# A change to a kernel

A Trainium2 kernel in raw Bass. Each change is traced through the code before it is run; then its result is given, and at the end why.

## The inputs

From the reference program:

~~~python
D_MODEL = 1024
BATCH = 1
SEQ = 256
DEPTH = 2
PLE_DIM = 256
EPS = 1e-6
N_ATTN_HEADS = 8
N_BUCKETS = 32
MAX_DISTANCE = 128
SC_WIDTH = D_MODEL // 2
CONV_WIDTH = 3
SWA_HEADS = N_ATTN_HEADS
SWA_KV_HEADS = 2
SWA_HEAD_DIM = (D_MODEL // 2) // SWA_HEADS
SWA_WINDOW = 128
SWA_BLOCK = 128
SWA_Q_WIDTH = SWA_HEADS * SWA_HEAD_DIM
SWA_KV_WIDTH = SWA_KV_HEADS * SWA_HEAD_DIM
D_IN_EVEN = 3 * SC_WIDTH + SWA_Q_WIDTH + 2 * SWA_KV_WIDTH
MOBA_HEADS = N_ATTN_HEADS
MOBA_HEAD_DIM = D_MODEL // MOBA_HEADS
MOBA_BLOCK = 256
MOBA_TOPK = 3
MOBA_Q_CHUNK = 32
D_FF = ((8 * D_MODEL // 3 + 127) // 128) * 128
N_EXPERTS = 8
TOP_K = 2
D_FF_EXPERT = 7 * D_MODEL // 2
N_EVEN = (DEPTH + 1) // 2
N_ODD = DEPTH // 2
kernel_name = "hybrid_conv_swa_moba_moe_trunk"
_drawn_inputs = setup_inputs
def setup_inputs(seed: int = 0) -> dict:
    key = jax.random.key(seed)
    ks = iter(jax.random.split(key, 40))
    f32 = jnp.float32
    def dense(shape, fan_in):
        return jax.random.normal(next(ks), shape, f32) * (fan_in ** -0.5)
    def gain(shape):
        return 1.0 + 0.05 * jax.random.normal(next(ks), shape, f32)
    return {
        "x": jax.random.normal(next(ks), (BATCH, SEQ, D_MODEL), f32),
        "p": jax.random.normal(next(ks), (DEPTH, BATCH, SEQ, PLE_DIM), f32),
        "rel_bias": 0.5 * jax.random.normal(next(ks), (N_BUCKETS, N_ATTN_HEADS), f32),
        "final_norm": gain((D_MODEL,)),
        "e_norm_mix": gain((N_EVEN, D_MODEL)),
        "e_w_in": dense((N_EVEN, D_MODEL, D_IN_EVEN), D_MODEL),
        "e_conv_w": dense((N_EVEN, CONV_WIDTH, SC_WIDTH), CONV_WIDTH),
        "e_sinks": 0.5 * jax.random.normal(next(ks), (N_EVEN, SWA_HEADS), f32),
        "e_w_out": dense((N_EVEN, SC_WIDTH + SWA_Q_WIDTH, D_MODEL), SC_WIDTH + SWA_Q_WIDTH),
        "e_norm_ffn": gain((N_EVEN, D_MODEL)),
        "e_ffn_gate": dense((N_EVEN, D_MODEL, D_FF), D_MODEL),
        "e_ffn_up": dense((N_EVEN, D_MODEL, D_FF), D_MODEL),
        "e_ffn_down": dense((N_EVEN, D_FF, D_MODEL), D_FF),
        "e_norm_ple": gain((N_EVEN, D_MODEL)),
        "e_ple_gate": dense((N_EVEN, D_MODEL, D_MODEL), D_MODEL),
        "e_ple_proj": dense((N_EVEN, PLE_DIM, D_MODEL), PLE_DIM),
        "o_norm_mix": gain((N_ODD, D_MODEL)),
        "o_w_qkv": dense((N_ODD, D_MODEL, 3 * D_MODEL), D_MODEL),
        "o_w_o": dense((N_ODD, D_MODEL, D_MODEL), D_MODEL),
        "o_norm_ffn": gain((N_ODD, D_MODEL)),
        "o_router": dense((N_ODD, D_MODEL, N_EXPERTS), D_MODEL),
        "o_exp_gate": dense((N_ODD, N_EXPERTS, D_MODEL, D_FF_EXPERT), D_MODEL),
        "o_exp_up": dense((N_ODD, N_EXPERTS, D_MODEL, D_FF_EXPERT), D_MODEL),
        "o_exp_down": dense((N_ODD, N_EXPERTS, D_FF_EXPERT, D_MODEL), D_FF_EXPERT),
        "o_norm_ple": gain((N_ODD, D_MODEL)),
        "o_ple_gate": dense((N_ODD, D_MODEL, D_MODEL), D_MODEL),
        "o_ple_proj": dense((N_ODD, PLE_DIM, D_MODEL), PLE_DIM),
    }
def setup_inputs(seed=0):
    import zlib
    import numpy as np
    out = dict(_drawn_inputs(seed))
    spreads = {}
    factors = {'e_sinks': 4.742, 'o_norm_ple': 66.872, 'e_norm_ple': 3.262, 'o_norm_mix': 2.96}
    for name, (base, spread) in spreads.items():
        noise = np.random.default_rng([zlib.crc32(name.encode()), seed]).standard_normal(out[name].shape)
        drawn = base * np.exp(spread * noise) if base else spread * noise
        out[name] = jnp.asarray(drawn.astype(out[name].dtype))
    for name, factor in factors.items():
        out[name] = (out[name] * factor).astype(out[name].dtype)
    return out
~~~

## The kernel

This version passes the check below. Parts that the changes do not touch are left out, as marked.

~~~python
from contextlib import ExitStack
import numpy as np
import concourse.bass as bass
from concourse import mybir
F32 = mybir.dt.float32
F32R = mybir.dt.float32r
I32 = mybir.dt.int32
U32 = mybir.dt.uint32
ALU = mybir.AluOpType
ACT = mybir.ActivationFunctionType
AX = mybir.AxisListType.X
P = 128
SEQ, D, HEADS, BUCKETS, PLE = 256, 1024, 8, 32, 256
TT = SEQ // P
KC = D // P
EPS = 1e-6
HALF = 512
MASKED = -1e30
DIAGS = 3 * P
# ... lines 20 to 26 left out
CUT = 7 * P
UP = 2 * CUT
BLOCKS = D_FFE // UP
PARTS = CUT // P
# ... lines 31 to 33 left out
SMALL = P // 2
# ... lines 35 to 39 left out
TILE = 2048
RAW, HI, LO = 6, 4, 3
# ... lines 42 to 47 left out
PROJ1_T = OUT1_T + 4
MOE_T = PROJ1_T + 1
RING = (2, 3, 4, 5, 0, 1, 6, 7)
STEP_TILES = 48
SKIP = 8
DUO_TILES = STEP_TILES * BLOCKS
# ... lines 54 to 61 stand in the diff
assert all((MOE_T + i) % RAW == RING[i] for i in range(RAW))
C_IDENT, C_TRI, C_IOTA, C_ONES = 0, P, 2 * P, 3 * P
C_BEFORE = 4 * P
C_EIDX = C_BEFORE + EXPERTS * EXPERTS
# ... lines 66 to 91 left out
def trunk(nc, x, p, rel_bias, final_norm, e_norm_mix, e_w_in, e_conv_w, e_sinks, e_w_out,
# ... lines 93 to 101 left out
    with ExitStack() as ctx:
        def sb(name, shape, dt=F32):
            return ctx.enter_context(nc.sbuf_tensor(name, shape, dt))
        def sem(name):
            return ctx.enter_context(nc.semaphore(name))
        raw = sb("raw", [P, RAW, TILE])
        w_hi = sb("w_hi", [P, HI, TILE], F32R)
        w_lo = sb("w_lo", [P, LO, TILE], F32R)
        h = sb("h", [P, TT, D])
        xn = sb("xn", [P, TT, D])
        x_hi = sb("x_hi", [P, KC, SEQ], F32R)
# ... lines 113 to 120 stand in the diff
        ring = [raw[:, i] for i in range(RAW)] + [raw_6[:, :], raw_7[:, :]]
        r_raw = sb("r_raw", [P, KC, EXPERTS])
        r_hl = sb("r_hl", [P, KC, 2, EXPERTS], F32R)
        r_hi, r_lo = r_hl[:, :, 0], r_hl[:, :, 1]
        zeros_r = sb("zeros_r", [P, P], F32R)
        gainT = sb("gainT", [P, KC, 6])
        q_scale = sb("q_scale", [P, TT])
# ... lines 128 to 139 stand in the diff
        work = sb("work", [P, 6 * D])
        gain_rows = work[0:6, 0:D]
        rdiag = score[:, 0, 0:SEQ]
        hg = work[:, 4 * D:6 * D].rearrange("p (t n) -> p t n", t=TT)
        gated_up = work[:, 2 * HALF:3 * HALF]
        proj1 = bias[:, 0:6].rearrange("p h m -> p (h m)")[:, 0:2 * D].rearrange("p (b n) -> p b n", b=4)
        oh = work[0:BUCKETS + 1, 4224:4992]
        taps = work[0:3 * SC // P, 4992:5120]
        p_raw = work[:, 5 * D:6 * D].rearrange("p (l t n) -> p l t n", l=2, t=TT)
# ... lines 149 to 155 left out
        conv_a = work[:, 3712:4224].rearrange("p (j t) -> p j t", j=2)
        q1T = work[:, 0:2 * D].rearrange("p (j t) -> p j t", j=HEADS)
        k1T = work[:, 2 * D:4 * D].rearrange("p (j t) -> p j t", j=HEADS)
        v1 = work[:, 4 * D:6 * D].rearrange("p (t n) -> p t n", t=TT)
        hid = work[:, 0:UP]
        sig = work[:, 2 * D:4 * D].rearrange("p (b n) -> p b n", b=4)
        xg_sb = work[:, 4 * D:5 * D]
        zero_rows = work[:, 4 * D:5 * D]
# ... lines 164 to 176 stand in the diff
        gain = bias.rearrange("p h m -> p (h m)")[:, 2 * D:3 * D]
        route = work[:, 4 * D:5 * D]
        logitT = work[0:2 * EXPERTS, 5 * D:5 * D + SEQ]
        ffn_silu = work[:, 0:D].rearrange("p (t n) -> p t n", t=TT)
        ffn_hid = work[:, D:2 * D].rearrange("p (t n) -> p t n", t=TT)
        ffn_hi = [m_hi[:, 4 * i:4 * i + 4] for i in range(2)]
        ffn_lo = [m_lo[:, 4 * i:4 * i + 4] for i in range(2)]
        jobs = sb("jobs", [P, EXTRA + 1, 2, 2, TT])
# ... lines 185 to 195 left out
        R = lambda a, n: route[:, a:a + n]
# ... lines 197 to 206 left out
        before = cst[:, C_BEFORE:C_EIDX].rearrange("p (e f) -> p e f", e=E)
# ... lines 208 to 231 left out
        is_small = R(984, 8)
        banks = [ctx.enter_context(nc.psum_tensor(f"banks{i}", [P, 2 * HALF], F32)) for i in range(4)]
        bank = [banks[i // 2][:, i % 2 * HALF:(i % 2 + 1) * HALF] for i in range(8)]
        in_halves = lambda a: a.rearrange("p (f n) -> p f n", f=2)
# ... lines 236 to 242 stand in the diff
        gain_rows_loaded, gain_loaded = sem("gain_rows_loaded"), sem("gain_loaded")
        gainT_ready, gainT_made = sem("gainT_ready"), sem("gainT_made")
        rstd_made, rdiag_made = sem("rstd_made"), sem("rdiag_made")
        rrow_ready, rrow_made, rows_scaled = sem("rrow_ready"), sem("rrow_made"), sem("rows_scaled")
# ... lines 247 to 254 left out
        xT_ready, x_hi_made, x_lo_made = sem("xT_ready"), sem("x_hi_made"), sem("x_lo_made")
# ... lines 256 to 260 left out
        scores_ready, negmax_ready, exp_made = sem("scores_ready"), sem("negmax_ready"), sem("exp_made")
        probs_ready, probT_ready, probT_made = sem("probs_ready"), sem("probT_ready"), sem("probT_made")
        oT_ready, oT_hi_made, oT_lo_made = sem("oT_ready"), sem("oT_hi_made"), sem("oT_lo_made")
# ... lines 264 to 294 left out
        def tile_at(i, j=None, b=None):
            n = MOE_T - SKIP + i
            if j is not None:
                n = n + DUO_TILES * j
            return n if b is None else n + STEP_TILES * b
        def wide_tiles(j=None):
            return OPEN_WIDE if j is None else WIDE_AT
        def wide_no(w, j=None, b=None):
            n = MOE_T + w
            if j is not None:
                n = n + STEP_WIDE * BLOCKS * j
# ... lines 306 to 315 stand in the diff
                r = r + (STEP_TILES // len(RING)) * b
            return tile_loaded[slot], 16 * r + 16
        def chunk_of(q, c0=0):
            first = c0 + q // 2 * 2 * P
            return slice(first + q % 2, first + 2 * P, 2) if q < PARTS - 1 else slice(first, first + P)
# ... lines 321 to 338 left out
        TURN_BANKS = {0: (4, 5, 6, 7), 1: (4, 5, 6, 7), 2: (4, 6, 5, 7), 3: (4, 6, 5, 7), 4: (4, 5, 6, 7), 5: (2, 3, 0, 1)}
        def wait_sum(eng, done, b, n):
            eng.wait_ge(*((tile_used, n + 1) if b == 3 else (sum_ready, 3 * done + (b if done == 4 else BANKS.index(b)) + 1)))
        @block.sync
        def _(sp):
            def load(n, src):
                if n >= RAW:
                    sp.wait_ge(lo_made, n - RAW + 1)
                place_tile(n % RAW, src)
            def place_tile(slot, src):
                sp.dma_start(ring[slot][:, 0:src.shape[1] * src.shape[2]].rearrange("p (c n) -> p c n", c=src.shape[1]), src)\
                  .then_inc(tile_loaded[slot], 16)
            def cols_of(w, c0, n, k0=0, k=KC):
                return w[k0 * P:(k0 + k) * P, c0:c0 + n].rearrange("(c p) n -> p c n", p=P)
            def rows_of(w, pair):
                return w[pair * 2 * P:(pair + 1) * 2 * P, :].rearrange("(c p) n -> p c n", p=P)
            for t in range(TT):
                sp.dma_start(h[:, t], x[0, t * P:(t + 1) * P, :]).then_inc(x_loaded[t], 16)
# ... lines 357 to 386 left out
            for i in range(4):
                load(OUT1_T + i, rows_of(o_w_o[0], i))
            load(PROJ1_T, rows_of(o_ple_proj[0], 0))
            eg = o_exp_gate[0].rearrange("e (c p) (b n) -> e b p c n", p=P, n=UP)
            eu = o_exp_up[0].rearrange("e (c p) (b n) -> e b p c n", p=P, n=UP)
            by_block = o_exp_down[0].rearrange("e (b r) n -> e b r n", r=CUT)
            ed = by_block[:, :, 0:(PARTS - 1) * P].rearrange("e b (i p c) n -> e b i p c n", p=P, c=2)
# ... lines 394 to 399 stand in the diff
                    elif i - SKIP == RAW:
                        sp.wait_ge(logitT_ready, 1)
# ... lines 402 to 408 stand in the diff
                else:
# ... lines 410 to 416 stand in the diff
            def down(e, of, ks, at, j, b):
                for k in ks:
                    block = BLOCKS * of + k // 4
                    load_part(ed[e, block, k % 4] if k % 4 < 3 else ed_last[e, block], at + k - ks[0], j, b)
            def second_part(wide, small, of, j, b):
                down(wide, of, range(4), 32, j, b)
                up(eu, small, of, 36, j, b)
                down(wide, of, range(4, 8), 44, j, b)
            def superstep(wide, of, small_was, of_was, small, j, b):
                up(eg, wide, of, 0, j, b)
                down(small_was, of_was, range(8), 8, j, b)
                up(eu, wide, of, 16, j, b)
                up(eg, small, of, 24, j, b)
                second_part(wide, small, of, j, b)
            def wide_of(j):
# ... lines 432 to 446 stand in the diff
                else:
                    k = OPEN_GATE.index(i)
                    load_part(eg[first_small, 0, :, k:k + 1], i, None, None)
            second_part(0, first_small, 0, None, None)
            def pair(j):
                wide, small = wide_of(j), small_of(j)
                superstep(wide, 1, small, 0, small, j, 1)
                sp.wait_ge(jobs_ready, 1)
# ... lines 455 to 458 left out
            last = last_duo(sp)
            with sp.Fori(DUOS - 2, last) as j:
                pair(j)
            wide, small = wide_of(last), small_of(last)
            superstep(wide, 1, small, 0, small, last, 1)
# ... lines 464 to 471 stand in the diff
                sp.wait_ge(late_out if t else early_out, half + 1)
                sp.dma_start(out[0, t * P:(t + 1) * P, cols], xn[:, t, cols]).then_inc(out_stored, 16)
            sp.wait_ge(out_stored, 16 * 4)
        @block.gpsimd
        def _(pool):
            def load_bias(layer):
                for col, n in ((0, 2 * P), (2 * P, P)):
                    pool.dma_start(bias[:, :, col:col + n],
                                   bass.AP(tensor=diag_dram.tensor, offset=layer * DIAGS,
                                           ap=[[1, P], [2 * DIAGS, HEADS], [1, n]])).then_inc(bias_loaded[layer], 16)
# ... lines 482 to 556 left out
            def route_rows():
# ... lines 558 to 572 left out
                with pool.Fori(0, last) as j:
# ... lines 574 to 576 left out
                    pool.dma_start(small_ids[:, :], ids_dram[bass.ds((j + 1) * SMALL + SMALL_ROWS, SMALL), :]).then_inc(ids_loaded, 16)
# ... lines 578 to 607 left out
        def _(act):
# ... lines 609 to 612 left out
            def split(n, at=None, rounds=None, size=TILE):
                at = n if at is None else at
                rounds = n // RAW if rounds is None else rounds
                act.wait_ge(tile_loaded[at % RAW], 16 * rounds + 16)
                act.activation(w_hi[:, at % HI, 0:size], raw[:, at % RAW, 0:size], ACT.Copy).then_inc(hi_made, 1)
# ... lines 618 to 628 left out
            def highs(i, half):
                for g in range(2 * half, 2 * half + 2):
                    act.wait_ge(xT_ready, 4 * i + g + 1)
                    if i == 4:
                        act.activation(x_hi[:, 2 * g:2 * g + 2, :], bank[TURN_BANKS[i][g]][:, :].rearrange("p (k t) -> p k t", k=2),
                                       ACT.Copy).then_inc(x_hi_made, 2)
# ... lines 635 to 638 left out
            def norm(i, between):
                if i == 0:
                    for q in range(4):
                        square(i, q)
                    for l in range(2):
                        act.wait_ge(diag_ready, l + 1)
                        act.activation(diag[:, l * DIAGS:(l + 1) * DIAGS], bank[2 + l][0:HEADS, 0:DIAGS], ACT.Copy).then_inc(diag_copied, 1)
# ... lines 646 to 656 left out
            def row_of_rstd(use):
                act.wait_ge(rrow_ready, use)
                act.activation(rrow[:, :], bank[7][:, 0:SEQ], ACT.Copy).then_inc(rrow_made, 1)
            def attention(layer, lead, extra, late=lambda hd: None):
# ... lines 661 to 670 left out
                def output(hd):
                    act.wait_ge(oT_ready, first + hd + 1)
                    dst, src = head_out(layer, hd, m_hi)
                    act.activation(dst, src, ACT.Copy).then_inc(oT_hi_made, 1)
# ... lines 675 to 680 left out
                for hd in range(HEADS):
# ... lines 682 to 689 left out
                    act.activation(probT[:, hd % 2], bank[6][:, 0:DIAGS], ACT.Copy).then_inc(probT_made, 1)
# ... lines 691 to 694 left out
            def split_q(n):
                act.wait_ge(tile_loaded[n], 16)
                for dst, src in zip(by_group(w_hi[:, n], True), by_group(raw[:, n], False)):
                    ins = act.activation(dst, src, ACT.Copy)
                ins.then_inc(hi_made, 1)
# ... lines 700 to 705 left out
            for j in range(4):
                act.activation(q0T[:, j], bank[j][:, 0:SEQ], ACT.Copy).then_inc(q0_made, 1)
            split(Q0_T + 1 + HI)
            act.wait_ge(tile_used, KV_T + 1)
            act.activation(k0T, bank[4][:, 0:SEQ], ACT.Copy).then_inc(kv0_made, 1)
            act.activation(v0T, bank[4][:, SEQ:2 * SEQ], ACT.Copy).then_inc(kv0_made, 1)
            split(KV_T + HI)
            act.wait_ge(taps_ready, 1)
            act.activation(conv_w[:, :], bank[1][:, 0:12], ACT.Copy).then_inc(taps_made, 1)
            for l in range(2):
                act.wait_ge(pT_ready, l + 1)
                act.activation(p_hi[:, l], bank[6 + l][:, :].rearrange("p (c t) -> p c t", c=2), ACT.Copy).then_inc(p_hi_made, 1)
            act.wait_ge(vT_ready, 1)
            for r in range(2):
                act.activation(v0[:, :, :, r].rearrange("p t g d -> p (t g) d"),
                               bank[5][:, 0:SEQ].rearrange("p (u d) -> p u d", d=SWA_D), ACT.Copy).then_inc(v0_made, 1)
            act.wait_ge(r_weighted, 1)
            act.activation(r_hi, r_raw[:, :, :], ACT.Copy).then_inc(r_hi_made, 1)
            def conv_copy(n):
                act.wait_ge(tile_used, CONV_T + n + 1)
                i, part = n // 3, n % 3
                if part == 0:
                    if i:
                        act.wait_ge(conv_made, 1)
                    act.activation(c_sb, bank[(3 * i) % 4][:, :].rearrange("p (j t) -> p j t", j=2), ACT.Copy).then_inc(c_made, 1)
            def conv_rest(n):
                i, part = n // 3, n % 3
                if part == 2:
                    act.wait_ge(conv_made, i + 1)
                    act.activation(m_hi[:, 2 * i:2 * i + 2], conv_a, ACT.Copy).then_inc(conv_hi_made, 1)
# ... lines 736 to 766 left out
            def ffn_turned(b, parity, banks, cols=HALF):
                for t in range(TT):
                    act.wait_ge(hid_turned, TT * b + t + 1)
                    act.activation(ffn_hi[parity][:, 0:cols // P, t * P:(t + 1) * P],
                                   bank[banks[t]][:, 0:cols].rearrange("p (c t) -> p c t", t=P), ACT.Copy).then_inc(hid_hi_made, 1)
# ... lines 772 to 807 left out
            def early_half(half):
# ... lines 809 to 811 left out
                act.activation(xn[:, 0, cols], hg[:, 0, cols], ACT.Copy, scale=rstd[:, 0:1]).then_inc(early_out, 1)
# ... lines 813 to 834 left out
            act.dma_start(y_dram[SMALL_ROWS + (DUOS - 1) * SMALL:, :].rearrange("(j p) d -> p j d", p=SMALL),
                          zero_rows[0:SMALL].unsqueeze(1).broadcast_to((SMALL, EXTRA + 1, D))).then_inc(y_stored, 16)
# ... lines 837 to 843 left out
            def qkv_tile(i):
# ... lines 845 to 849 left out
                if part == 1:
                    act.activation(q1T[:, 2 * pair:2 * pair + 2], bank[i % 4][:, :].rearrange("p (j t) -> p j t", j=2),
                                   ACT.Copy).then_inc(q1_made, 1)
# ... lines 853 to 869 left out
            act.activation(logitT, bank[0][0:2 * EXPERTS, 0:SEQ], ACT.Copy).then_inc(logitT_made, 1)
            act.wait_ge(rstd_made, 5)
            for t in range(TT):
                act.activation(xn[:, t], h[:, t], ACT.Copy, scale=rstd[:, t:t + 1]).then_inc(rows_scaled, 1)
            act.wait_ge(route_exp_ready, 1)
            for t in range(TT):
                act.activation(route[:, 32 + 8 * t:40 + 8 * t], route[:, 8 * t:8 * t + 8], ACT.Exp,
                               bias=route[:, 24 + t:25 + t]).then_inc(route_exp_made, 1)
            step(OUT1_T + 3)
            load_table(3, ACT.Silu)
            def projected(b):
                act.wait_ge(*((tile_used, PROJ1_T + 1) if b == 3 else (proj_ready, b + 1)))
                act.activation(proj1[:, b], bank[b][:, :], ACT.Copy).then_inc(proj_made, 1)
            def gathered(half, j=None):
                act.wait_ge(gather_ready, half + 1 if j is None else 3 * j + (half + 1))
                src = bank[half + (4 if j is None else 0)]
# ... lines 886 to 889 left out
            def gathered_small(j=None):
                act.wait_ge(gather_ready, 3 if j is None else 3 * j + 3)
                src = bank[6 if j is None else 5]
                for k in range(KC):
                    ins = act.activation(x_small[:, k, :], src[:, k * SMALL:(k + 1) * SMALL], ACT.Copy,
                                         scale=gainT[:, k, 4:5])
                ins.then_inc(xg_hi_made, 1)
            def used(i, j, b):
                act.wait_ge(tile_used, tile_at(i, j, b) + 1)
            def split_wide(w, j, b):
# ... lines 900 to 906 stand in the diff
            def silu_wide(j, b):
                for g in range(2):
                    act.activation(in_halves(hid[:, g * CUT:(g + 1) * CUT]), halves_of(g), ACT.Silu).then_inc(e_silu_made, 1)
            def turned_wide(j, b):
                for g in range(2):
                    act.wait_ge(hidT_ready, 2 * steps_done(j, b) + (g + 1))
                    act.activation(hidT_hi[:, g * PARTS:(g + 1) * PARTS], turned(2 * g if j is None else g), ACT.Copy).then_inc(hidT_hi_made, 1)
            def silu_small(at=2):
                act.activation(in_halves(hid_s), halves_of(at), ACT.Silu).then_inc(s_silu_made, 1)
            def turned_small(s):
                act.wait_ge(s_turned, s)
                act.activation(hidT_s, turned(2), ACT.Copy).then_inc(s_hidT_made, 1)
            def y_wide(j, used_no):
                act.wait_ge(y_stored, 48 * j + 32)
                act.wait_ge(tile_used, used_no + 1)
                for half in range(2):
                    act.activation(y_sb[:, half * HALF:(half + 1) * HALF], bank[6 + half], ACT.Copy).then_inc(y_made, 1)
            def second_part(j, b, turn_next=False, placing=False):
# ... lines 925 to 933 left out
                if placing:
                    act.wait_ge(pickT_ready, 1)
                    act.activation(place, bank[0], ACT.Copy).then_inc(place_made, 1)
                for w in range(20, 24):
                    next_wide(w, j, b)
            def step_of(b, j, first=False, final=False):
# ... lines 940 to 952 left out
                if first:
                    act.wait_ge(s_y_made, 2 * j + 2)
                    for half in range(2):
                        act.dma_start(y_dram[bass.ds(j * SMALL + SMALL_ROWS, SMALL), half * HALF:(half + 1) * HALF],
                                      y_s[half * SMALL:(half + 1) * SMALL]).then_inc(y_stored, 16)
# ... lines 958 to 991 left out
            with act.Fori(DUOS - 2, last) as j:
                step_of(1, j)
                step_of(2, j, first=True)
# ... lines 995 to 1003 stand in the diff
                gate_high(i)
            n = GATE1_T + DUO_TILES * nj
            norm(5, lambda: gate_high(3))
# ... lines 1007 to 1010 left out
        def _(pe):
# ... lines 1012 to 1024 left out
            def wait_high(n):
                pe.wait_ge(hi_made, n + 1)
# ... lines 1027 to 1095 left out
            def attention(layer, qT_of, kT_of, v_of, lead, extra, out_tile):
                def scores(hd):
# ... lines 1098 to 1106 left out
                    pe.matmul(b[:, P:DIAGS], q[:, P:SEQ], k, start=True, stop=True).then_inc(scores_ready, 1)
                def output(hd):
# ... lines 1109 to 1118 left out
                    pe.matmul(o[:, P:SEQ], v[1], pT[:, 2 * P:DIAGS], start=False, stop=True).then_inc(oT_ready, 1)
# ... lines 1120 to 1392 left out
            def proj(kk, banks):
                wait_tile(PROJ1_T)
# ... lines 1395 to 1449 left out
            def turn_wide(g, j, b):
                pe.wait_ge(e_hid_made, 2 * steps_done(j, b) + (g + 1))
                for q in range(PARTS):
                    mm = pe.transpose(banks[2 * g if j is None else g][:, q * P:(q + 1) * P], hid[:, chunk_of(q, g * CUT)], ident)
                mm.then_inc(hidT_ready, 1)
            def turn_hid(s):
                pe.wait_ge(s_hid_made, s)
                for q in range(PARTS):
                    mm = pe.transpose(banks[2][:, q * P:(q + 1) * P], hid_s[:, chunk_of(q)], ident)
                mm.then_inc(s_turned, 1)
# ... lines 1460 to 1467 stand in the diff
                def product(x, w, fs=range(4), start=False, stop=False):
                    for f in fs:
                        mm = pe.matmul(bank[first + f][:, 0:CUT // 2], x[:, k], w[:, f], start=start, stop=stop)
                    return mm
# ... lines 1472 to 1480 left out
                    product(xw_hi, hi, start=k == 0)
                if rows is not None and k % 4 == 0:
                    pe.wait_ge(xg_lo_made, k // 4 + 1)
                product(xw_lo, hi)
# ... lines 1485 to 1491 stand in the diff
                        mm = pe.matmul(bank[first + f][half * SMALL:(half + 1) * SMALL, 0:CUT // 2], x_small[:, k, :], w[:, 2 * half + f],
                                       start=k == 0, stop=k == KC - 1, tile_position=(0, half * SMALL), skip_group_check=True)
                mm.then_inc(tile_used, 1)
            def wide_down(k, i, j, b, start=False, stop=False):
                w = 16 + k
                parts = wide_tile(w, D)
                c0 = PARTS * (k // 4) + 2 * (k % 4)
# ... lines 1499 to 1510 left out
                for half in range(2):
                    product(half, 1, 0)
                wait_tile(wide_no(w, j, b))
# ... lines 1514 to 1520 stand in the diff
                for kk in range(chunks):
                    for half in range(2):
                        mm = pe.matmul(bank[4][half * SMALL:(half + 1) * SMALL, :], hidT_s[:, 2 * (k % 4) + kk, rows],
                                       w[:, kk, half * HALF:(half + 1) * HALF], start=(k, kk) == (0, 0), stop=(k, kk) == (7, chunks - 1),
                                       tile_position=(0, half * SMALL), skip_group_check=True)
# ... lines 1526 to 1614 left out
            nj = last + 1
            gate(5, wide_no(0, nj), GATE1_T)
        @block.vector
        def _(ve):
# ... lines 1619 to 1623 left out
            def split(n, at=None, size=TILE):
                at = n if at is None else at
                if at is not n or n >= LO:
                    ve.wait_ge(tile_used, n - LO + 1)
                ve.wait_ge(hi_made, n + 1)
# ... lines 1629 to 1648 left out
            def lows(i, halves=(0, 1), pairs=(0, 1)):
                for k in [4 * half + c for half in halves for c in range(2 * pairs[0], 2 * pairs[-1] + 2)]:
                    ve.wait_ge(x_hi_made, KC * i + k // 2 * 2 + 2)
                    if i == 4:
                        if k % 2 == 0:
                            ve.tensor_tensor(x_lo[:, k:k + 2, :], bank[TURN_BANKS[i][k // 2]][:, :].rearrange("p (k t) -> p k t", k=2),
                                             x_hi[:, k:k + 2, :], ALU.subtract).then_inc(x_lo_made, 2)
                        continue
                    src = bank[TURN_BANKS[i][k // 2]][:, (k % 2) * SEQ:(k % 2 + 1) * SEQ]
                    ve.scalar_tensor_tensor(out=x_lo[:, k, :], in0=src, scalar=gainT[:, k, i:i + 1], in1=x_hi[:, k, :],
                                            op0=ALU.mult, op1=ALU.subtract).then_inc(x_lo_made, 1)
# ... lines 1660 to 1692 left out
            def add_banks(first, done, n, quarters=QUARTERS):
                for half, t in quarters:
                    wait_sum(ve, done, 2 * t + half, n)
                    at, src = h[:, t, half * HALF:(half + 1) * HALF], bank[first + 2 * t + half][:, :]
                    ve.tensor_tensor(at, at, src, ALU.add).then_inc(h_ready, 1)
            def attention(layer, scale, lead, extra, early=lambda hd: None):
                first = layer * HEADS
                def maxima(hd):
                    a = first + hd
                    s, st = score[:, a % 2], stat[:, a % 2]
                    ve.wait_ge(scores_ready, a + 1)
# ... lines 1704 to 1718 left out
                def output(hd):
                    ve.wait_ge(oT_hi_made, first + hd + 1)
                    dst, src = head_out(layer, hd, m_lo)
                    ve.tensor_tensor(dst, src, head_out(layer, hd, m_hi)[0], ALU.subtract).then_inc(oT_lo_made, 1)
                if layer == 1:
                    lead()
                def probabilities(hd):
# ... lines 1726 to 1732 left out
                    ve.tensor_scalar(s[:, P:DIAGS], s[:, P:DIAGS], st[:, 4, 1:2], None, ALU.mult).then_inc(probs_ready, 1)
# ... lines 1734 to 1758 left out
            def split_q(n):
                ve.wait_ge(hi_made, n + 1)
# ... lines 1761 to 1781 left out
            for l in range(2):
                ve.wait_ge(p_hi_made, l + 1)
                ve.tensor_tensor(p_lo[:, l], bank[6 + l][:, :].rearrange("p (c t) -> p c t", c=2), p_hi[:, l],
                                 ALU.subtract).then_inc(p_lo_made, 1)
            ve.wait_ge(r_hi_made, 1)
            ve.tensor_tensor(r_lo, r_raw[:, :, :], r_hi, ALU.subtract).then_inc(r_lo_made, 1)
# ... lines 1788 to 1795 left out
            def conv_tile(n):
# ... lines 1797 to 1799 left out
                if part == 1:
                    ve.wait_ge(c_made, i + 1)
                    link(ve.tensor_tensor(cu[:, 2 * i:2 * i + 2, 2:SEQ + 2], c_sb, ps, ALU.mult))
                    for tap in range(3):
                        for j in range(2):
                            src, w = cu[:, 2 * i + j, tap:tap + SEQ], conv_w[:, 4 * tap + 2 * i + j:4 * tap + 2 * i + j + 1]
# ... lines 1806 to 1839 left out
            def ffn_low(b, parity, banks, cols=HALF):
                for t in range(TT):
                    ve.wait_ge(hid_hi_made, TT * b + t + 1)
                    at = (slice(None), slice(0, cols // P), slice(t * P, (t + 1) * P))
                    ve.tensor_tensor(ffn_lo[parity][at], bank[banks[t]][:, 0:cols].rearrange("p (c t) -> p c t", t=P),
                                     ffn_hi[parity][at], ALU.subtract).then_inc(hid_lo_made, 1)
# ... lines 1846 to 1945 left out
            for t in range(TT):
                ve.tensor_scalar(pick[:, t], iota, pos1[:, t, 0:1], -1.0, ALU.subtract, ALU.is_equal).then_inc(pick_made, 1)
# ... lines 1948 to 1962 left out
            def name_experts():
# ... lines 1964 to 1967 left out
                for t in range(TT):
                    ve.tensor_scalar(pick_s[:, t], iota[:, 0:SMALL], small_pos[:, t:t + 1], -1.0, ALU.subtract, ALU.is_equal)                        .then_inc(pick_made, 1)
# ... lines 1970 to 1988 left out
            def gathered(half, j=None):
                ve.wait_ge(xg_hi_made, half + 1 if j is None else 3 * j + (half + 1))
                src = bank[half + (4 if j is None else 0)]
# ... lines 1992 to 2005 left out
            def lo(w, j=None, b=None):
                back, size = w - LO, wide_size(w % STEP_WIDE)
                i = wide_tiles(j)[w] if w < STEP_WIDE else STEP_TILES + WIDE_AT[w - STEP_WIDE]
                if back < 0 and j is None:
                    ve.wait_ge(tile_used, wide_no(back) + 1)
                elif back < 0:
                    ve.wait_ge(tile_used, tile_at(STEP_TILES + back, j, b + (-1)) + 1)
# ... lines 2013 to 2019 stand in the diff
                ve.wait_ge(e_silu_made, 2 * steps_done(j, b) + 2)
                for g in range(2):
                    part = in_halves(hid[:, g * CUT:(g + 1) * CUT])
                    ve.tensor_tensor(part, part, halves_of(g + 2 if j is None else g), ALU.mult).then_inc(e_hid_made, 1)
            def low_wide(g, j, b):
                ve.wait_ge(hidT_hi_made, 2 * steps_done(j, b) + (g + 1))
                at = slice(g * PARTS, (g + 1) * PARTS)
                ve.tensor_tensor(hidT_lo[:, at], turned(2 * g if j is None else g), hidT_hi[:, at], ALU.subtract).then_inc(hidT_lo_made, 1)
            def hidden_small(j, b):
                ve.wait_ge(tile_used, tile_at(43, j, b) + 1)
# ... lines 2030 to 2101 left out
            ve.wait_ge(jobs_ready, 1)
            ve.wait_ge(y_stored, 48 * last + 32)
            gated_picks(last)
            step_of(1, last, final=True)
# ... lines 2106 to 2112 stand in the diff
            gate_low(0)
            gate_low(1)
            scattered()
            lows(5)
            gate_low(2)
            ve.wait_ge(tile_used, GATE1_T + DUO_TILES * nj + 1)
            gate_low(LO)
# ... lines 2120 to 2138 left out
~~~

## The check

Each version is built for the chip and then run in the instruction-level simulator with its race detector on. The run must end, and the outputs must be finite and agree with the reference within bounds. A version can fail by a data race, a semaphore race, a deadlock, NaN or inf, wrong values, a read of memory that it has not written, or a refusal by the build. The simulator fills memory that was never written with NaN and refuses most reads of bytes that still belong to an earlier tile. The race detector takes semaphore waits and drains, with what follows from them, as order. Queue order serves between TensorE's matmuls and transposes, except in the row-tile case below; on another engine it does not order a compute instruction's write after an earlier compute instruction's read, whatever the distance. It also counts as data races, when nothing orders them, two engines on one PSUM bank and 32-partition quadrant, reads included; two matmuls from different row tiles of one tiling mode into one bank and quadrant; and two Pool instructions in which different Q7 cores both read or both write the same 16 partitions, the cores being counted from each operand's start partition. A wait on an engine's compute instruction covers its earlier compute instructions. Most reads of SBUF or PSUM bytes last written under another tensor's name are refused, padding included.

## Change 1, to the kernel above

~~~diff
--- before.py
+++ after.py
@@ -54,8 +54,10 @@
 GATE1_T = MOE_T
 WIDE_AT = (*range(0, 8), *range(16, 24), *range(32, 36), *range(44, 48))
 OPEN_UP = (16, 17, 19, 21, 23, 24, 26, 27)
+SPARE_AT = OPEN_UP[:4]
 OPEN_GATE = (18, 20, 22, 25, 28, 29, 30, 31)
 OPEN_WIDE = (*range(8, 16), *OPEN_UP, *range(32, 36), *range(44, 48))
+GATE_AT = (STEP_TILES, STEP_TILES + 1, STEP_TILES + 4, STEP_TILES + 5)
 STEP_WIDE = len(WIDE_AT)
 CYCLE = 12
 assert all(CYCLE % n == 0 for n in (RAW, HI, LO)) and STEP_TILES % len(RING) == 0 and STEP_WIDE % CYCLE == 0
@@ -113,8 +115,9 @@
         with nc.sbuf_tensor("x_lo", [P, KC, SEQ], F32R) as x_lo:
             pass
         raw_6 = sb("raw_6", [P, TILE])
-        m_hi = sb("m_hi", [P, KC, SEQ], F32R)
-        m_lo = sb("m_lo", [P, KC, SEQ], F32R)
+        with nc.sbuf_tensor("m_hi", [P, KC, SEQ], F32R) as m_hi, nc.sbuf_tensor("m_lo", [P, KC, SEQ], F32R) as m_lo:
+            pass
+        spare_m = sb("spare_m", [P, 2, KC * SEQ])
         with nc.sbuf_tensor("p_hi", [P, 2, 2, SEQ], F32R) as p_hi, nc.sbuf_tensor("p_lo", [P, 2, 2, SEQ], F32R) as p_lo:
             pass
         raw_7 = sb("raw_7", [P, TILE])
@@ -128,12 +131,13 @@
         rrow = sb("rrow", [P, SEQ])
         cst = sb("cst", [P, C_END])
         rel = sb("rel", [BUCKETS + 1, HEADS])
-        bias = sb("bias", [P, HEADS, DIAGS])
+        bias_scores = sb("bias_scores", [P, (HEADS + 4) * DIAGS])
+        bias = bias_scores[:, 0:HEADS * DIAGS].rearrange("p (h m) -> p h m", h=HEADS)
         sink = sb("sink", [P, HEADS])
         conv_w = sb("conv_w", [P, 3 * SC // P])
         ssq = sb("ssq", [P, 4, TT])
         rstd = sb("rstd", [P, TT])
-        scores = sb("scores", [P, 4, DIAGS])
+        scores = bias_scores[:, HEADS * DIAGS:].rearrange("p (b n) -> p b n", b=4)
         score, probT = scores[:, 0:2], scores[:, 2:4]
         stat = sb("stat", [P, 2, 5, TT])
         diag = probT[0:HEADS].rearrange("p b n -> p (b n)")
@@ -164,13 +168,14 @@
         y_of = [[xn[:, 0], xn[:, 1]], [bias.rearrange("p h m -> p (h m)")[:, 2 * D:3 * D], work[:, 4 * D:5 * D]]]
         y_sb = work[:, 2 * D:3 * D]
         y_s = work[:, 3 * D:3 * D + HALF]
-        pick = work[:, 3 * D:3 * D + 2 * P].rearrange("p (t s) -> p t s", t=TT)
-        pick_s = work[:, 3 * D + 2 * P:3 * D + 3 * P].rearrange("p (t s) -> p t s", t=TT)
+        pick = work[:, 5504:5504 + 2 * P].rearrange("p (t s) -> p t s", t=TT)
+        pick_s = work[:, 5504 + 2 * P:5504 + 3 * P].rearrange("p (t s) -> p t s", t=TT)
         pick_g = work[:, 2 * D:2 * D + 4 * P].rearrange("p (q t s) -> p q t s", q=2, t=TT)
+        spares = [work[:, UP:2 * UP], bias_scores[:, 2 * D:2 * D + UP], spare_m[:, 0], spare_m[:, 1]]
         place = work[:, 3 * D + 4 * P:4 * D]
         hid_s = work[:, 5 * D:5 * D + CUT]
-        x_small = scores.rearrange("p b n -> p (b n)")[:, 0:KC * SMALL].rearrange("p (k t) -> p k t", k=KC)
-        hidT_s = scores.rearrange("p b n -> p (b n)")[:, KC * SMALL:KC * SMALL + CUT].rearrange("p (q t) -> p q t", q=PARTS)
+        x_small = bias_scores[:, 11 * DIAGS - P:12 * DIAGS].rearrange("p (k t) -> p k t", k=KC)
+        hidT_s = bias_scores[:, HEADS * DIAGS:HEADS * DIAGS + CUT].rearrange("p (q t) -> p q t", q=PARTS)
         xw_hi, xw_lo = x_hi[:, :, 0:P], x_hi[:, :, P:2 * P]
         hidT_hi = m_hi.rearrange("p a (b s) -> p (a b) s", s=P)[:, 0:2 * PARTS]
         hidT_lo = m_lo.rearrange("p a (b s) -> p (a b) s", s=P)[:, 0:2 * PARTS]
@@ -236,7 +241,7 @@
         halves_of = lambda n: in_halves(banks[n][:, :])[:, :, 0:CUT // 2]
         turned = lambda n: banks[n][:, 0:CUT].rearrange("p (c t) -> p c t", t=P)
         scatter_bank = {(0, 0): bank[6], (0, 1): bank[0], (1, 0): bank[7], (1, 1): bank[1]}
-        tile_loaded = [sem(f"tile_loaded{i}") for i in range(len(RING))]
+        tile_loaded = [sem(f"tile_loaded{i}") for i in range(len(RING) + len(SPARE_AT))]
         hi_made, lo_made, tile_used = sem("hi_made"), sem("lo_made"), sem("tile_used")
         x_loaded, cst_loaded = [sem("x_loaded0"), sem("x_loaded1")], sem("cst_loaded")
         diag_in_loaded, aux_loaded = sem("diag_in_loaded"), sem("aux_loaded")
@@ -306,10 +311,19 @@
             return n if b is None else n + STEP_WIDE * b
         def wide_size(w):
             return UP if w < 16 else TILE if w % 4 < 3 else TILE // 2
+        def ring_no(i):
+            return i - sum(s < i for s in SPARE_AT)
+        def spare(i, j):
+            return j is None and i in SPARE_AT
+        def raw_of(i, j):
+            return spares[SPARE_AT.index(i)] if spare(i, j) else ring[RING[(ring_no(i) if j is None else i - len(SPARE_AT)) % len(RING)]]
         def landed(i, j=None, b=None):
-            slot = RING[i % len(RING)]
+            if spare(i, j):
+                return tile_loaded[len(RING) + SPARE_AT.index(i)], 16
+            n = ring_no(i) if j is None else i - len(SPARE_AT)
+            slot = RING[n % len(RING)]
             r = len(range(slot, MOE_T, RAW)) if slot < RAW else 0
-            r = r + i // len(RING) - SKIP // len(RING)
+            r = r + n // len(RING) - SKIP // len(RING)
             if j is not None:
                 r = r + (DUO_TILES // len(RING)) * j
             if b is not None:
@@ -394,6 +408,10 @@
             ed_last = by_block[:, :, (PARTS - 1) * P:].rearrange("e b (c p) n -> e b p c n", p=P)
             def slot_free(i, j, b):
                 was = i - len(RING)
+                if spare(i, j):
+                    q = SPARE_AT.index(i)
+                    sp.wait_ge(*((scores_ready, 2 * HEADS) if q == 0 else (oT_ready, 2 * HEADS) if q == 1 else (tile_used, PROJ1_T)))
+                    return
                 if j is None and was < SKIP:
                     if i - SKIP < RAW:
                         sp.wait_ge(lo_made, MOE_T - RAW + (i - SKIP) + 1)
@@ -402,7 +420,9 @@
                     else:
                         sp.wait_ge(tile_used, MOE_T)
                     return
-                if was < 0:
+                if j is None:
+                    was = next(t for t in range(SKIP, i) if t not in SPARE_AT and ring_no(t) == ring_no(i) - len(RING))
+                elif was < 0:
                     was, b = was + STEP_TILES, b + (-1)
                 if was in wide_tiles(j):
                     sp.wait_ge(lo_made, wide_no(wide_tiles(j).index(was), j, b) + 1)
@@ -410,7 +430,8 @@
                     sp.wait_ge(tile_used, tile_at(was, j, b) + 1)
             def load_part(src, i, j, b):
                 slot_free(i, j, b)
-                place_tile(RING[i % len(RING)], src)
+                sp.dma_start(raw_of(i, j)[:, 0:src.shape[1] * src.shape[2]].rearrange("p (c n) -> p c n", c=src.shape[1]), src)\
+                  .then_inc(landed(i, j)[0], 16)
             def up(w, e, of, at, j, b):
                 for k in range(KC):
                     load_part(w[e, of, :, k:k + 1], at + k, j, b)
@@ -432,15 +453,20 @@
                 return sp.value_load(job_int[0:1, bass.ds(j, 1)], min_val=0, max_val=EXPERTS - 1)
             def small_of(j):
                 return sp.value_load(job_int[0:1, bass.ds(j + MOST, 1)], min_val=0, max_val=EXPERTS - 1)
-            up(eg, 0, 0, SKIP, None, None)
+            for k in range(RAW):
+                load_part(eg[0, 0, :, k:k + 1], SKIP + k, None, None)
+            for k in range(len(SPARE_AT)):
+                load_part(eu[0, 0, :, k:k + 1], SPARE_AT[k], None, None)
+            for k in range(RAW, KC):
+                load_part(eg[0, 0, :, k:k + 1], SKIP + k, None, None)
             for t in range(TT):
                 sp.wait_ge(rows_scaled, t + 1)
                 sp.dma_start(xn_dram[t * P:(t + 1) * P, :], xn[:, t]).then_inc(xn_stored, 16)
-            for k in range(2):
-                load_part(eu[0, 0, :, k:k + 1], OPEN_UP[k], None, None)
             sp.wait_ge(ids_ready, 1)
             first_small = sp.value_load(job_int[0:1, MOST:MOST + 1], min_val=0, max_val=EXPERTS - 1)
             for i in range(18, 32):
+                if i in SPARE_AT:
+                    continue
                 if i in OPEN_UP:
                     k = OPEN_UP.index(i)
                     load_part(eu[0, 0, :, k:k + 1], i, None, None)
@@ -464,8 +490,8 @@
             for k in range(8):
                 down(small, 1, range(k, k + 1), STEP_TILES + k, last, 1)
             for i in range(4):
-                sp.wait_ge(tile_used, tile_at(STEP_TILES + i, last, 1) + 1)
-                place_tile(RING[i], rows_of(o_ple_gate[0], i))
+                sp.wait_ge(tile_used, tile_at(GATE_AT[i], last, 1) + 1)
+                place_tile(RING[(GATE_AT[i] - len(SPARE_AT)) % len(RING)], rows_of(o_ple_gate[0], i))
             for b in range(4):
                 t, half = b // 2, b % 2
                 cols = slice(half * HALF, (half + 1) * HALF)
@@ -900,7 +926,7 @@
                 size = wide_size(w % STEP_WIDE)
                 i = wide_tiles(j)[w] if w < STEP_WIDE else STEP_TILES + WIDE_AT[w - STEP_WIDE]
                 act.wait_ge(*landed(i, j, b))
-                act.activation(w_hi[:, (MOE_T + w) % HI, 0:size], ring[RING[i % len(RING)]][:, 0:size], ACT.Copy).then_inc(hi_made, 1)
+                act.activation(w_hi[:, (MOE_T + w) % HI, 0:size], raw_of(i, j)[:, 0:size], ACT.Copy).then_inc(hi_made, 1)
             def next_wide(w, j, b):
                 used(wide_tiles(j)[w - HI], j, b)
                 split_wide(w, j, b)
@@ -995,9 +1021,8 @@
             step_of(1, last, final=True)
             nj = last + 1
             def gate_high(i):
-                at = RING[i]
-                act.wait_ge(tile_loaded[at], 16 * (len(range(at, MOE_T, RAW)) + (DUO_TILES // len(RING)) * nj) + 16)
-                act.activation(w_hi[:, (GATE1_T + i) % HI], ring[at], ACT.Copy).then_inc(hi_made, 1)
+                act.wait_ge(*landed(GATE_AT[i] + len(RING), last, 1))
+                act.activation(w_hi[:, (GATE1_T + i) % HI], raw_of(GATE_AT[i], last), ACT.Copy).then_inc(hi_made, 1)
             turned_small(steps_done(last, 2))
             y_wide(last, tile_at(47, last, 1))
             for i in range(3):
@@ -1460,8 +1485,8 @@
             def wide_tile(w, n):
                 return [a.rearrange("p (c n) -> p c n", n=n) for a in
                         (w_hi[:, (MOE_T + w) % HI, 0:wide_size(w)], w_lo[:, (MOE_T + w) % LO, 0:wide_size(w)])]
-            def raw_tile(i, size, n):
-                return ring[RING[i % len(RING)]][:, 0:size].rearrange("p (c n) -> p c n", n=n)
+            def raw_tile(i, j, size, n):
+                return raw_of(i, j)[:, 0:size].rearrange("p (c n) -> p c n", n=n)
             def wide_up(first, k, i, j, b, rows=None):
                 w = wide_tiles(j).index(i)
                 hi, lo = wide_tile(w, CUT // 2)
@@ -1485,7 +1510,7 @@
                 wait_tile(wide_no(w, j, b))
                 product(xw_hi, lo, stop=k == KC - 1).then_inc(tile_used, 1)
             def small_up(k, i, j, b, first=4):
-                w = raw_tile(i, UP, CUT // 2)
+                w = raw_tile(i, j, UP, CUT // 2)
                 pe.wait_ge(*landed(i, j, b))
                 for f in range(2):
                     for half in range(2):
@@ -1514,7 +1539,7 @@
                 product(0, 0, 1, end=stop and k == 7)
                 product(1, 0, 1, end=stop and k == 7).then_inc(tile_used, 1)
             def small_down(k, i, j, b):
-                w = raw_tile(i, TILE if k % 4 < 3 else TILE // 2, D)
+                w = raw_tile(i, j, TILE if k % 4 < 3 else TILE // 2, D)
                 rows = slice(k // 4 * SMALL, (k // 4 + 1) * SMALL)
                 chunks = 2 if k % 4 < 3 else 1
                 pe.wait_ge(*landed(i, j, b))
@@ -2013,7 +2038,7 @@
                 else:
                     ve.wait_ge(tile_used, tile_at(wide_tiles(j)[back], j, b) + 1)
                 ve.wait_ge(hi_made, wide_no(w, j, b) + 1)
-                ve.tensor_tensor(w_lo[:, (MOE_T + w) % LO, 0:size], ring[RING[i % len(RING)]][:, 0:size],
+                ve.tensor_tensor(w_lo[:, (MOE_T + w) % LO, 0:size], raw_of(i, j)[:, 0:size],
                                  w_hi[:, (MOE_T + w) % HI, 0:size], ALU.subtract).then_inc(lo_made, 1)
             def hidden_wide(j, b):
                 ve.wait_ge(tile_used, tile_at(OPEN_UP[-1] if j is None else 23, j, b) + 1)
@@ -2106,7 +2131,7 @@
             nj = last + 1
             def gate_low(i):
                 ve.wait_ge(hi_made, wide_no(i, nj) + 1)
-                ve.tensor_tensor(w_lo[:, (GATE1_T + i) % LO], ring[RING[i]], w_hi[:, (GATE1_T + i) % HI], ALU.subtract)\
+                ve.tensor_tensor(w_lo[:, (GATE1_T + i) % LO], raw_of(GATE_AT[i], last), w_hi[:, (GATE1_T + i) % HI], ALU.subtract)\
                     .then_inc(lo_made, 1)
             ve.wait_ge(tile_used, tile_at(47, last, 1) + 1)
             small_sums(tile_at(STEP_TILES + 7, last, 1))
~~~

### Trace

1. Hunks in order.
   - `SPARE_AT` = (16,17,19,21), `GATE_AT` = (48,49,52,53).
   - `m_hi`/`m_lo` are released and `spare_m` takes their space. `bias` and `scores` become views of `bias_scores`.
   - `pick`, `pick_s`, `x_small` and `hidT_s` move, and `spares` is new.
   - Four `tile_loaded` semaphores are added, with `ring_no`, `spare`, `raw_of` and a new `landed`.
   - `slot_free`, `load_part` and the opening load order change.
   - The four gate loads move to other slots, with `gate_high` and `gate_low`.
   - Act, PE and Vector raw reads go through `raw_of`.

2. Sizes. CUT = 896, UP = 1792, BLOCKS = 2, DUO_TILES = 96. `bias_scores` is 12*384 = 4608 columns, the old 3072 + 1536. `spare_m` is 4096 columns, the old `m_hi` plus `m_lo`. SBUF does not grow. A part of `up` is [P,1,1792], and each spare has at least 1792 columns. The views are plain step-1 slices. Four semaphores are added. The total count is in left-out lines.

3. Does the ring numbering stay continuous? Opening tiles 8..15 have ring numbers 8..15, so slots 2,3,4,5,0,1,6,7. Tile 18 gets 16 (slot 2), 20 gets 17 (slot 3), 22 gets 18, 23 gets 19, 47 gets 43. Tile 0 of j=0, b=1 should be 44. `landed` uses n = -4, slot RING[4] = 0, and r = base - 1 - 1 + 6 = base + 4. By count, 44//8 - 1 = 4. They agree. In the middle, tile 24 has n = 20, so r = base + 2 - 1 + 6 = base + 7, and number 68 gives 68//8 - 1 = 7. With j None and i at 48 or more, `ring_no` subtracts 4 too. No mismatch.

4. Does each ring load wait for the right earlier reader? Tile 18 (number 16) finds `was` = 8, a wide tile, so it waits on `lo_made`. Tile 22 finds 10 and 27 finds 15. Tile 28 (number 24) finds 18, a small tile, and waits for `tile_used` of 18. Tile 0 of b=1 uses was = 40, b=0; number 44 - 8 = 36 is opening tile 40. Tile 4 uses was = 44, index 20 in both `WIDE_AT` and `OPEN_WIDE`. Each wait names the slot's last reader.

5. Can the new order on sync block itself? It is 8..13, then 16,17,19,21, then 14,15, then the `xn` stores, then `ids_ready`. The spare waits are `scores_ready` 16, `oT_ready` 16 and `tile_used` PROJ1_T. All come from attention 1 and its output projection, whose tiles, up to PROJ1_T, were issued before. Tiles 14 and 15 keep their waits on `logitT_ready` and on MOE_T. Nothing in that chain needs a later sync load, so no cycle forms.

6. Spare 0 is `work[:, 1792:3584]`. Attention 1 keeps q1T at 0:2048 and k1T at 2048:4096. `scores_ready` grows once per head, eight per layer, so 16 means PE has read both. `hid` ends at 1792 and `place` begins at 3584. `y_sb`, `y_s` and `pick_g` lie inside, but `y_wide` follows the down tiles, `y_s` the small down products, and `gated_picks(last)` runs in the last duo, all behind the use of tile 16. The old `pick` at 3072 would overlap, and it has moved. The scratch output of `square` is in left-out lines.

7. Does the moved `pick` meet anything? It covers 5504:5760 and `pick_s` 5760:5888. `logitT` ends at 5376 and `route` at 5120. `v1` covers the columns, but PE reads it before the end of the output projection, from which routing follows. `hid_s` is 5120:6016 and does overlap. `silu_small` writes it after the small gate products, which need `x_small`, which needs the PE gather from `pick_s`. So the picks are read first. `place` has 512 columns, the shape of `pick_g` rather than `pick`, so the printed lines show no late read of `pick`. This is closed as far as printed.

8. Spare 1 is `bias_scores[:, 2048:3840]`: bias heads from 5 on and both `score` buffers. `oT_ready` 16 follows the transposes of the last probabilities, so Vector and Act work on score and bias has finished. `proj1` ends at 2048. `gain` and `y_of` share 2048:3072 and are needed at the end. `rdiag` is 3072:3328: would a norm-4 use land on the loading tile? Norm 4 copies `x_hi` with no row factor, and `xn` takes `scale=rstd[:, t:t + 1]`; no printed line of norm 4 calls `row_of_rstd`. The calls themselves are left out.

9. `x_small` is 4096:4608, 512 columns, clear of the spare. `hidT_s` is 3072:3968 and overlaps it. Its writer `turned_small` waits `s_turned`, whose PE transposes follow PE's use of tile 17, which needs both hi and lo, the only reads of spare 1. `hidT_s` and `x_small` are disjoint. Closed.

10. Spares 2 and 3 lie over `m_hi` and `m_lo`. `tile_used` at PROJ1_T covers OUT1_T+3, the last reader of the attention output. The next writes are `hidT_hi` by Act and `hidT_lo` by Vector. They wait `hidT_ready` and `hidT_hi_made`, which follow `hidden_wide`, which waits for the last up tile, 27. Are bytes read under a foreign name? DMA writes `spare_m` and Act and Vector read `spare_m`. Afterwards `m_hi` columns 0:1792 are rewritten under their own name before PE reads them, so the name rule holds.

11. Do the final gate tiles match? Tiles 48..55 occupy slots 0,1,6,7,2,3,4,5. `GATE_AT` gives slots 0,1,2,3. Each load waits for `tile_used` of exactly that tile. `gate_high(0)` asks for landed(56,last,1): n = 52, slot 0, r = base + 6 - 1 + 6 + 12*last = base + 11 + 12*last. Tile 48 itself has base + 10, so this is the next load. `gate_high(2)` has n = 56, slot 2, base + 12, after tile 52 with base + 11. The DMA completes its semaphore only when the data has landed, as the Trainium skill's DMA page says of the full 16. `gate_low` reads the same views behind `hi_made`.

12. Each new semaphore gets a single load and a single target of 16, so no other increment can meet the wait. The symbolic count built in `load_part` is discarded; only the semaphore is taken. PE's `raw_tile` receives small tiles only, none of them spare.

13. No fault stands. The riskiest new access is the DMA of tile 17 over the score buffers, closed by `(oT_ready, 2 * HEADS)`. What remains is left-out code that might touch `work[:, 1792:3584]`, `rdiag` or columns 5504:5888 during routing. The forecast is that the version passes.

Verdict before the run: it passes the check (chance of passing: 80 in 100).

### Result

The version passed the check.

## Why change 1 passed

A near version failed with a data race:

~~~text
RaceCondition: Single-core race (core 0)
READ(raw_6) without proper synchronization with prior op WRITE(x_lo) which is DVE instruction #715, but this READ is only synchronized with DVE instructions through #714.
[cut]
~~~

From that version to this one:

~~~diff
--- before.py
+++ after.py
@@ -58,4 +58,5 @@
 OPEN_GATE = (18, 20, 22, 25, 28, 29, 30, 31)
 OPEN_WIDE = (*range(8, 16), *OPEN_UP, *range(32, 36), *range(44, 48))
+GATE_AT = (STEP_TILES, STEP_TILES + 1, STEP_TILES + 4, STEP_TILES + 5)
 STEP_WIDE = len(WIDE_AT)
 CYCLE = 12
@@ -490,6 +491,6 @@
                 down(small, 1, range(k, k + 1), STEP_TILES + k, last, 1)
             for i in range(4):
-                sp.wait_ge(tile_used, tile_at(STEP_TILES + i, last, 1) + 1)
-                place_tile(RING[(STEP_TILES + i - len(SPARE_AT)) % len(RING)], rows_of(o_ple_gate[0], i))
+                sp.wait_ge(tile_used, tile_at(GATE_AT[i], last, 1) + 1)
+                place_tile(RING[(GATE_AT[i] - len(SPARE_AT)) % len(RING)], rows_of(o_ple_gate[0], i))
             for b in range(4):
                 t, half = b // 2, b % 2
@@ -1021,6 +1022,6 @@
             nj = last + 1
             def gate_high(i):
-                act.wait_ge(*landed(STEP_TILES + len(RING) + i, last, 1))
-                act.activation(w_hi[:, (GATE1_T + i) % HI], raw_of(STEP_TILES + len(RING) + i, last), ACT.Copy).then_inc(hi_made, 1)
+                act.wait_ge(*landed(GATE_AT[i] + len(RING), last, 1))
+                act.activation(w_hi[:, (GATE1_T + i) % HI], raw_of(GATE_AT[i], last), ACT.Copy).then_inc(hi_made, 1)
             turned_small(steps_done(last, 2))
             y_wide(last, tile_at(47, last, 1))
@@ -2131,5 +2132,5 @@
             def gate_low(i):
                 ve.wait_ge(hi_made, wide_no(i, nj) + 1)
-                ve.tensor_tensor(w_lo[:, (GATE1_T + i) % LO], raw_of(STEP_TILES + len(RING) + i, last), w_hi[:, (GATE1_T + i) % HI], ALU.subtract)\
+                ve.tensor_tensor(w_lo[:, (GATE1_T + i) % LO], raw_of(GATE_AT[i], last), w_hi[:, (GATE1_T + i) % HI], ALU.subtract)\
                     .then_inc(lo_made, 1)
             ve.wait_ge(tile_used, tile_at(47, last, 1) + 1)
~~~

Moving four opening tiles to spares shifts the ring by four, so the closing gate tiles could most easily have broken.

In the near version they followed tiles 48 to 51. Their ring numbers 44 to 47 give `RING` entries 0, 1, 6, 7, so gate tile 2 sat in `raw_6`. The code declares `x_lo` in a `with` whose body is `pass`, then `raw_6` of the same 2048 columns, so they share bytes. Vector runs `lows(5)`, which writes `x_lo`, before `gate_low(2)`, which reads the raw tile to form the low part. The message names `READ(raw_6)` against DVE `WRITE(x_lo)`. The reader is `gate_low(2)`: Act calls `gate_high(2)` before `norm(5, ...)`, while Vector calls `gate_low(2)` directly after `lows(5)`, and the repair changes only the gate tiles. The bytes would also be overwritten, so a wait alone would not restore them (not run).

`GATE_AT` = 48, 49, 52, 53 has ring numbers 44, 45, 48, 49, hence slots 0, 1, 2, 3, all inside `raw`, which shares nothing with `x_lo`. The load waits for `tile_used` of the tile that last held each slot, and `landed(GATE_AT[i] + len(RING), last, 1)` asks for the next load there. The deciding rules are the code's aliasing and the stated check's demand for ordered accesses.

On a chip. No chip run of this version is shown, and a pass in the simulator leaves that open.

The trace in hindsight. Step 11 came nearest. Its slots 0, 1, 2, 3 and counts base + 11 and base + 12 recount correctly, but it tests only the load, its semaphore and the wait of `gate_low` on `hi_made`. It never asks what Vector writes over slot 6 between the gate reads. It thus holds the fact that makes the version safe without the reason, and step 13 names tile 17 as the riskiest access instead.

Steps 6, 7 and 8 leaned on left-out lines about the scratch of `square`, the last reads of `pick` and calls of `row_of_rstd`. The pass settles those doubts for the simulator's check only.

To carry over. When a change shifts a buffer ring's numbering, recompute which physical buffer each later tile gets, and check whether that buffer shares bytes with a tensor written while the tile is still to be read, as `raw_6` does with `x_lo`.
